# A change to a kernel

A Trainium2 kernel in raw Bass. Each change is traced through the code before it is run; then its result is given, and at the end why.

## The inputs

From the reference program:

~~~python
D_MODEL = 1024
BATCH = 1
SEQ = 256
DEPTH = 1
DEC_BATCH = 8
DEC_SEQ = 8
PAST_LEN = 2048
PAGE_SIZE = 128
SSD_D_INNER = D_MODEL
SSD_HEADDIM = 64
SSD_HEADS = SSD_D_INNER // SSD_HEADDIM
SSD_GROUPS = 2
SSD_STATE = 128
SSD_CONV = 4
SSD_CHUNK = 128
SSD_CONV_DIM = SSD_D_INNER + 2 * SSD_GROUPS * SSD_STATE
S5_WIDTH = D_MODEL
S5_GROUP = 16
S5_GROUPS = S5_WIDTH // S5_GROUP
S5_STATE = 64
IN_PROJ_SPLITS = (
    SSD_D_INNER,
    SSD_D_INNER + SSD_CONV_DIM,
    SSD_D_INNER + SSD_CONV_DIM + SSD_HEADS,
    SSD_D_INNER + SSD_CONV_DIM + SSD_HEADS + S5_WIDTH,
    SSD_D_INNER + SSD_CONV_DIM + SSD_HEADS + S5_WIDTH + D_MODEL,
)
IN_PROJ_DIM = SSD_D_INNER + SSD_CONV_DIM + SSD_HEADS + S5_WIDTH + 2 * D_MODEL
MEM_LEN = 256
MEM_HEADS = 4
MEM_HEAD_DIM = D_MODEL // MEM_HEADS
MOE_GROUPS = 4
MOE_EXPERTS_PER_GROUP = 8
MOE_TOP_K = 2
MOE_D_FF = D_MODEL // 2
NORM_EPS = 1e-6
kernel_name = 'hybrid_ssd_s5_memxattn_hmoe_step'
~~~

The reference program's inputs, by name, type and shape:

~~~text
x_prompt: float32 [1, 256, 1024]
x_sample: float32 [8, 8, 1024]
state_conv: float32 [1, 8, 3, 1536]
state_ssd: float32 [1, 8, 16, 64, 128]
state_s5_re: float32 [1, 8, 64, 64]
state_s5_im: float32 [1, 8, 64, 64]
cache_mem_k: float32 [1, 8, 256, 4, 256]
cache_mem_v: float32 [1, 8, 256, 4, 256]
mem_prompt: float32 [1, 256, 1024]
norm_mix_g: float32 [1, 1024]
w_in: float32 [1, 1024, 5648]
conv_w: float32 [1, 4, 1536]
conv_b: float32 [1, 1536]
ssd_dt_bias: float32 [1, 16]
ssd_a_log: float32 [1, 16]
ssd_d: float32 [1, 16]
ssd_norm_g: float32 [1, 1024]
w_ssd_branch: float32 [1, 1024, 1024]
s5_lambda_re: float32 [1, 64, 64]
s5_lambda_im: float32 [1, 64, 64]
s5_log_step: float32 [1, 64]
s5_b_re: float32 [1, 64, 64, 16]
s5_b_im: float32 [1, 64, 64, 16]
s5_c_re: float32 [1, 64, 16, 64]
s5_c_im: float32 [1, 64, 16, 64]
s5_d: float32 [1, 1024]
w_glu: float32 [1, 1024, 2048]
b_glu: float32 [1, 2048]
w_mix_out: float32 [1, 1024, 1024]
norm_mem_q_g: float32 [1, 1024]
norm_mem_kv_g: float32 [1, 1024]
w_mem_q: float32 [1, 1024, 1024]
w_mem_k: float32 [1, 1024, 1024]
w_mem_v: float32 [1, 1024, 1024]
w_mem_o: float32 [1, 1024, 1024]
norm_ffn_g: float32 [1, 1024]
w_router_group: float32 [1, 1024, 4]
b_router_group: float32 [1, 4]
w_router_expert: float32 [1, 1024, 32]
b_router_expert: float32 [1, 32]
w_exp_gate: float32 [1, 4, 8, 1024, 512]
w_exp_up: float32 [1, 4, 8, 1024, 512]
w_exp_down: float32 [1, 4, 8, 512, 1024]
norm_final_g: float32 [1024]
~~~

## The kernel

This version passes the check below. Parts that the changes do not touch are left out, as marked.

~~~python
from contextlib import ExitStack
import concourse.bass as bass
from concourse import mybir
F32 = mybir.dt.float32
F32R = mybir.dt.float32r
I32 = mybir.dt.int32
ACT = mybir.ActivationFunctionType
ALU = mybir.AluOpType
AX = mybir.AxisListType
P = 128
D = 1024
KT = D // P
NP, NS = 256, 64
T = NP + NS
NB, LS = 8, 8
ROWS = (128, 128, 64)
NC = 3
CD = 1536
CT = CD // P
HEADS, HD = 16, 64
# ... lines 21 to 23 left out
MEM, MH, MD = 256, 4, 256
# ... lines 25 to 40 left out
BLOCKS = (
# ... lines 42 to 49 left out
    + [("gv0", "w_glu", 0), ("gg0", "w_glu", D), ("gv1", "w_glu", BLK), ("gg1", "w_glu", D + BLK)]
# ... lines 51 to 54 left out
BIDX = {b[0]: n for n, b in enumerate(BLOCKS)}
FILL = (
    [("xbc", m) for m in range(CT)]
# ... lines 58 to 63 stand in the diff
    j += [f"m{c}{h}" for c in range(2) for h in range(2)]
    j += ["s5h", "cvs"]
    j += [f"u5{m}" for m in range(KT)]
    j += [f"bt{q}" for q in range(4)] + [f"ct{q}" for q in range(4)]
    for st in range(NST):
# ... lines 69 to 84 stand in the diff
    for h in range(2):
        j += [f"gv{m}" for m in range(4 * h, 4 * h + 4)] + [f"gg{m}" for m in range(4 * h, 4 * h + 4)]
    j += [f"mx{n}{c}" for n in range(2) for c in range(NC)]
# ... lines 88 to 92 left out
    for b in range(NB):
        j += [f"kt{b}{i}" for i in range(4)] + [f"sp{b}", f"ot{b}"]
# ... lines 95 to 103 left out
for _n, _k in (("u5", KT), ("xbc", CT), ("mk", KT), ("z", KT), ("ga", KT), ("sb", KT), ("gb", KT), ("q", KT)):
    for _i in range(_k // 4):
        LAST[f"{_n}{_i}"] = f"{_n}{4 * _i + 3}"
for _i in range(2):
    LAST[f"mv{_i}"] = f"mv{2 * _i + 1}"
# ... lines 109 to 121 stand in the diff
    with ctx:
        def sb(name, shape, dt=F32):
            return ctx.enter_context(nc.sbuf_tensor(name, shape, dt))
        def sem(name):
            return ctx.enter_context(nc.semaphore(name))
# ... lines 127 to 133 stand in the diff
        xsplit = rounded("xsplit", work_at + 4 * 9984, 2 * D)
        hsplit = rounded("hsplit", work_at + 4 * 14080, 4 * TOPF)
        slots = [ring[:, 4096 * i:4096 * (i + 1)] for i in range(RING)]
        def w(at, *dims):
            n = 1
            for d in dims:
                n *= d
            v = work[:, at:at + n]
            return view(v, dims)
        def r(at, *dims):
            n = 1
            for d in dims:
                n *= d
            at += STAT_SLOTS * 4096
            return view(ring[:, at:at + n], dims)
# ... lines 149 to 155 left out
        ones = sb("ones", [P, P])
        upto = sb("upto", [P, P])
        before = sb("before", [P, P])
        upto_s = sb("upto_s", [NS, NB, LS])
        same_s = sb("same_s", [NS, NB, LS])
# ... lines 161 to 172 left out
        wdt = sb("wdt", [P, KT, HEADS])
        wr = sb("wr", [P, KT, NG + NG * NE])
        rbias = sb("rbias", [P, NG + NG * NE])
        dtb = sb("dtb", [P, HEADS])
        alog = sb("alog", [P, HEADS])
# ... lines 178 to 194 left out
        def bank(job):
            return psum[BANK[job][0]]
        def got(eng, job):
            b, turn = BANK[job]
            eng.wait_ge(full[b], turn + 1)
        def done(eng, job):
            b, turn = BANK[job]
            eng.wait_ge(free[b], turn + 1)
        def emptied(ins, job):
            ins.then_inc(free[BANK[job][0]], 1)
        block = ctx.enter_context(nc.Block())
        xt = r(0, NC, D)
        hnT = w(0, KT, T)
        u5T = w(2560, KT, T)
        kT = w(5120, KT, MEM)
# ... lines 210 to 244 left out
        kout = w(13056, 2, D)
        s5out = w(15104, 6, P)
        ncout = w(16128, CD)
# ... lines 248 to 269 stand in the diff
        mrg = w(15616, KT, T)
        thB = w(9216, KT, T)
        val = w(11776, 4, T)
        th = [w(18176 + 320 * i, T) for i in range(2)]
        h = w(20300, NC, D)
        hn = w(17920, D)
        hn2T = w(0, KT, T)
        qT = w(2560, KT, T)
        kv = [w(9216, 2, 2, D), view(slots[5], (2, 2, D))]
# ... lines 279 to 317 left out
        def keep_last(act, st):
# ... lines 319 to 321 left out
            act.activation(v[:, :, 1:9, st], sbuf[st % 3][:, :, NP:T].rearrange("p r (b l) -> p r b l", b=NB)[:, :, :, LS - 1],
                           ACT.Copy).then_inc(s["sl"], 1)
        @block.sync
        def _(sp):
            sp.dma_start(xt[:, 0:2, :], a["x_prompt"][0].rearrange("(c p) d -> p c d", p=P)).then_inc(s["ld_x"], 16)
            sp.dma_start(xt[0:NS, 2, :], a["x_sample"].rearrange("b l d -> (b l) d")).then_inc(s["ld_x"], 16)
            def load_block(n):
                name, weight, c0 = BLOCKS[n]
                if n >= STAT_SLOTS:
                    got(sp, LAST[BLOCKS[n - STAT_SLOTS][0]])
                sp.dma_start(slots[n % STAT_SLOTS].rearrange("p (k n) -> p k n", k=KT), wblock(weight, c0)).then_inc(
# ... lines 333 to 335 left out
            sp.dma_start(memraw, a["mem_prompt"][0].rearrange("(c p) d -> p c d", p=P)).then_inc(s["ld_mem"], 16)
            for n in range(2, BIDX["ga0"] + 1):
                load_block(n)
# ... lines 339 to 348 stand in the diff
                    sp.wait_ge(s["yn"], KT)
                    sp.dma_start(h[:, 0:2, :], a["x_prompt"][0].rearrange("(c p) d -> p c d", p=P)).then_inc(s["ld_h"], 16)
# ... lines 351 to 357 stand in the diff
                for i, name in enumerate(("cache_mem_k", "cache_mem_v")):
                    sp.dma_start(kv[b % 2][:, i], a[name][0, b].rearrange("(c p) h d -> p c (h d)", p=P)).then_inc(
                        s[f"ld_kv{b % 2}"], 16)
            for n in range(len(BLOCKS) - STAT_SLOTS, len(BLOCKS)):
                got(sp, LAST[BLOCKS[n][0]])
            sp.wait_ge(s["ob_full"], NB)
            for name, v in (("chunk_done", CD0), ("lo", LO0), ("hh", 2), ("hthi", 1), ("htlo", 1), ("y_free", 1), ("xlo", 1),
                            ("sc_free", 1)):
                sp.sem_inc(s[name], v)
            npass = load_passes(sp)
            with sp.Fori(0, npass) as rr:
                with sp.Fori(0, NG) as g:
                    for two in range(NE // 2):
                        for pos, (x, part, half) in enumerate(CHUNKS):
                            n = (rr * NG + g) * GCH + two * NCH + pos
                            slot, ex = pos % RAW, 2 * two + x
                            sp.wait_ge(s["lo"], n + 1)
# ... lines 375 to 380 left out
            sp.wait_ge(s["fin"], 1)
            sp.dma_start(gfin, a["norm_final_g"].rearrange("(a d) -> a d", a=1).to_broadcast([P, D])).then_inc(s["ld_fin"], 16)
        @block.gpsimd
        def _(pool):
            n = [0]
            def q(ins):
                n[0] += 1
                ins.then_inc(s["pool"], 1)
                pool.wait_ge(s["pool"], n[0])
# ... lines 390 to 457 left out
            pool.dma_start(o["mv"][0, 0].rearrange("(c p) a d -> p c (a d)", p=P), vm).then_inc(s["out_v"], 16)
            done(pool, "ko11")
            done(pool, "ko10")
            pool.dma_start(o["mk"][0, 0].rearrange("(c p) a d -> p c (a d)", p=P), kout).then_inc(s["out_k"], 16)
            done(pool, "s5o1")
            done(pool, "s5o0")
            for ri, part in enumerate(("re", "im")):
                pool.dma_start(o[part + "p"].rearrange("l b (s h) n -> (l b s) (h n)", h=2),
                               s5out[0:NST, ri]).then_inc(s["out_s5"], 16)
                for k in range(2):
                    pool.dma_start(o[part + "s"].rearrange("l b (s h) n -> (l b s) (h n)", h=2)[P * k:P * (k + 1)],
                                   s5out[:, 2 + 2 * ri + k]).then_inc(s["out_s5"], 16)
            done(pool, "nc2")
            done(pool, "nc1")
            pool.dma_start(o["cvp"].rearrange("l b t n -> (l b t) n"), ncout[0:3]).then_inc(s["out_cv"], 16)
# ... lines 473 to 479 stand in the diff
                pool.wait_ge(s["fy"], c + 1)
                if c < 2:
# ... lines 482 to 489 stand in the diff
            n = [0]
            def q(ins):
                n[0] += 1
                ins.then_inc(s["act"], 1)
                act.wait_ge(s["act"], n[0])
            def rows(dst, src, sem_):
                act.dma_start(dst, src).then_inc(s[sem_], 16)
            for at, name in ((V_MIX, "norm_mix_g"), (V_SSD, "ssd_norm_g"), (V_Q, "norm_mem_q_g"), (V_KV, "norm_mem_kv_g"),
                             (V_FFN, "norm_ffn_g"), (V_D5, "s5_d"), (V_GLU, "b_glu")):
                k = a[name].shape[1] // P
                rows(vecrow[at:at + k], a[name][0].rearrange("(k p) -> k p", p=P), "ld_par")
            rows(vecrow[V_CW:V_CB], a["conv_w"][0].rearrange("t (k p) -> (t k) p", p=P), "ld_par")
            rows(vecrow[V_CB:124], a["conv_b"][0].rearrange("(k p) -> k p", p=P), "ld_par")
            rows(lamrow[0:NST, 0], a["s5_lambda_re"][0].rearrange("(s h) n -> s (h n)", h=2), "ld_par")
            rows(lamrow[0:NST, 1], a["s5_lambda_im"][0].rearrange("(s h) n -> s (h n)", h=2), "ld_par")
# ... lines 505 to 520 left out
            def root(use, k=5):
                act.wait_ge(s["var"], use + 1)
                q(act.activation(rs0[:, 0:k], var[:, 0:k], ACT.Ln))
                act.activation(rs0[:, 0:k], rs0[:, 0:k], ACT.Exp, scale=-0.5).then_inc(s["rs0"], 1)
            act.wait_ge(s["consts"], 1)
            act.wait_ge(s["ld_x"], 32)
# ... lines 527 to 530 left out
            act.wait_ge(s["ld_mem"], 16)
# ... lines 532 to 536 left out
            act.activation(s5p[:, 0], lam[:, 2 * NST:3 * NST], ACT.Exp).then_inc(s["s5c"], 1)
            act.wait_ge(s["s5w"], 2)
            act.activation(s5p[:, 3], s5p[:, 1], ACT.Exp).then_inc(s["s5c"], 1)
# ... lines 540 to 554 left out
            def fill_evac(kind, m):
                job = f"{kind}{m}"
                got(act, job)
                if kind == "xbc":
                    if m >= 2:
                        act.wait_ge(s["convout"], m - 1)
                    dst = cvin[m % 2]
# ... lines 562 to 566 left out
                else:
                    emptied(act.activation(vm[:, m % 2, BLK * (m // 2):BLK * (m // 2 + 1)], bank(job)[:, :], ACT.Copy), job)
            def conv_silu(m):
                act.wait_ge(s["convout"], m + 1)
# ... lines 571 to 573 left out
                act.activation(xcT[:, m, NP:T].rearrange("p (b l) -> p b l", b=NB), src, ACT.Silu).then_inc(s["xc"], 1)
            act.wait_ge(s["inj"], 1)
            for st in range(NST):
# ... lines 577 to 579 left out
                act.activation(rm[st % 2], start[:, :], ACT.Copy, scale=s5p[:, 3, st:st + 1])
                emptied(act.activation(ub[st % 2][:, 0], bank(f"bu{st}r")[:, 0:T], ACT.Copy), f"bu{st}r")
                got(act, f"bu{st}i")
# ... lines 583 to 599 stand in the diff
            emptied(act.activation(s5out[:, 2:6].rearrange("p a n -> p (a n)"), bank("s5o1")[:, :], ACT.Copy), "s5o1")
# ... lines 601 to 613 stand in the diff
            act.activation(etot, tot, ACT.Exp).then_inc(s["etot"], 1)
            emptied(act.activation(ecs[:, :, P:192], bank("ecs")[:, :].rearrange("p (t l) -> p t l", t=KT), ACT.Exp), "ecs")
            for i in range(2):
                got(act, f"ecp{i}")
                emptied(act.activation(ecs[:, 4 * i:4 * i + 4, 0:P], bank(f"ecp{i}")[:, :].rearrange("p (t l) -> p t l", t=4),
                                       ACT.Exp), f"ecp{i}")
            for c in range(NC):
                R = ROWS[c]
                got(act, f"tb{c}")
                emptied(act.activation(btok[0:R, c].rearrange("p g n -> p (g n)"), bank(f"tb{c}")[0:R, 0:256], ACT.Copy), f"tb{c}")
                got(act, f"cb{c}")
                emptied(act.activation(cbT[0:R, c, :, 0:R], bank(f"cb{c}")[0:R, 0:2 * P].rearrange(
                    "p (g l) -> p g l", g=2)[:, :, 0:R], ACT.Copy), f"cb{c}")
# ... lines 627 to 646 stand in the diff
                                       ACT.Copy), f"hl{i}")
            for m in range(KT):
                got(act, f"z{m}")
# ... lines 650 to 652 left out
            for m in range(KT):
                act.wait_ge(s["y_done"], m + 1)
                act.activation(ysq[:, m], y[:, m], ACT.Square).then_inc(s["ysq"], 1)
            done(act, "ssy")
            q(act.activation(yr0, yv, ACT.Ln))
            act.activation(yr0, yr0, ACT.Exp, scale=-0.5).then_inc(s["yr"], 1)
            act.wait_ge(s["out_cv"], 32)
            act.wait_ge(s["out_s5"], 96)
            for m in range(KT):
                got(act, f"ga{m}")
                emptied(act.activation(mrg[:, m], bank(f"ga{m}")[:, 0:T], ACT.Tanh, scale=0.5), f"ga{m}")
            for m in range(KT):
                got(act, f"gb{m}")
                emptied(act.activation(thB[:, m], bank(f"gb{m}")[:, 0:T], ACT.Tanh, scale=0.5), f"gb{m}")
            for m in range(KT):
                if m % 4 == 0:
                    if m:
                        act.wait_ge(s["glu_used"], m)
                    for k in range(m, m + 4):
                        got(act, f"gv{k}")
                        emptied(act.activation(val[:, k - m], bank(f"gv{k}")[:, 0:T], ACT.Identity,
                                               bias=vec[:, V_GLU + k:V_GLU + k + 1]), f"gv{k}")
# ... lines 675 to 697 left out
            for b in range(NB):
# ... lines 699 to 706 left out
                act.activation(pr, psum[6][:, 0:MEM], ACT.Exp, bias=att[:, 0:1], accum_out=att[:, 1:2]).then_inc(s["pexp"], 1)
# ... lines 708 to 717 left out
            act.activation(rt[:, 2, :, 0:NG], rt[:, 1, :, 0:NG], ACT.Exp).then_inc(s["rt_e"], 1)
            act.wait_ge(s["rt_a"], 2)
            act.activation(rt[:, 12, :, 0:1], rt[:, 11, :, 0:1], ACT.Exp).then_inc(s["rt_e"], 1)
            npass = load_passes(act)
            with act.Fori(0, npass) as rr:
# ... lines 723 to 726 left out
                for g in range(NG):
                    act.wait_ge(s["gx_full"], rr * 13 + KT + g + 1)
                    act.activation(pgT[:, g], psum[(KT + g) % 4][:, 0:T], ACT.Copy).then_inc(s["gx_free"], 1)
                act.wait_ge(s["gx_full"], rr * 13 + 13)
                act.activation(cg[:, :], psum[0][:, 0:NG * NE], ACT.Copy).then_inc(s["gx_free"], 1)
                with act.Fori(0, NG) as g:
# ... lines 733 to 735 left out
                    act.activation(xhi, xg[:, bass.ds(g, 1)].rearrange("p g k l -> p (g k) l"), ACT.Copy).then_inc(s["xhi"], 1)
                    for two in range(NE // 2):
# ... lines 738 to 741 left out
                        def ht(x):
                            act.wait_ge(s["t_full"], (rr * NG + g) * NE + 2 * two + x + 1)
                            act.activation(hthi[x].rearrange("p j n -> p (j n)"), psum[4][:, :], ACT.Copy).then_inc(s["hthi"], 1)
                        for pos in range(NCH):
                            act.wait_ge(raw_in[pos % RAW], ((rr * NG + g) * (GCH // RAW) + two * (NCH // RAW) + pos // RAW + 1) * 16)
                            act.wait_ge(s["chunk_done"], b2 + pos - PAIR + 1 + CD0)
                            act.activation(whi[pos % PAIR], raw[pos % RAW], ACT.Copy).then_inc(s["hi"], 1)
# ... lines 749 to 759 left out
        def _(pe):
            at = [0]
            def take(job):
                assert PLAN[at[0]] == job, (PLAN[at[0]], job)
                at[0] += 1
                b, turn = BANK[job]
                if turn:
                    pe.wait_ge(free[b], turn)
                return psum[b]
            def end(ins, job):
                ins.then_inc(full[BANK[job][0]], 1)
            def tr(out, in_, rows=P):
                return nc.tensor.transpose(out, in_, ident[0:rows, 0:rows])
# ... lines 773 to 794 left out
            pe.wait_ge(s["ld_par"], 16 * 13)
# ... lines 796 to 808 left out
            pe.wait_ge(s["ld_s5"], 16 * 7)
# ... lines 810 to 822 left out
            for t_, src in (("bt", bx), ("ct", cx)):
                pe.wait_ge(s["bx"] if t_ == "bt" else s["cx"], 1)
                for i in range(4):
# ... lines 826 to 831 left out
                    end(ins, f"{t_}{i}")
# ... lines 833 to 838 left out
            def s5_out(st):
# ... lines 840 to 843 left out
                    pe.wait_ge(s["y5_free"], ft - 1)
                for ri in range(2):
# ... lines 846 to 851 stand in the diff
                    b = take(f"bu{st}{c}")
                    end(nc.tensor.matmul(b[:, 0:T], bT[32 * i:32 * i + 32, ft, ri], u5T[32 * i:32 * i + 32, ft],
                                         start=True, stop=True), f"bu{st}{c}")
                if st < len(FILL):
                    kind, m = FILL[st]
                    if kind == "xbc":
                        proj("xbc", m, hnT, T)
                    elif kind == "mk":
                        proj("mk", m, mnT, MEM)
                    else:
# ... lines 862 to 878 stand in the diff
                ins = tr(b[0:NST, P * ri:P * (ri + 1)], sl[:, ri, 0:NST])
            end(ins, "s5o0")
            b = take("s5o1")
            for ri in range(2):
                for k in range(2):
                    ins = tr(b[:, P * (2 * ri + k):P * (2 * ri + k + 1)], sl[:, ri, NST + P * k:NST + P * (k + 1)])
            end(ins, "s5o1")
            pe.wait_ge(s["convout"], CT)
            for i in range(3):
                b = take(f"nc{i}")
# ... lines 889 to 914 stand in the diff
            b = take("ecs")
            for hd in range(HEADS):
                t, q_ = hd // 2, 64 * (hd % 2)
                ins = cum_rows(b[q_:q_ + 64, NS * t:NS * (t + 1)], 2, hd, HD)
            end(ins, "ecs")
            for i in range(2):
                b = take(f"ecp{i}")
# ... lines 922 to 924 left out
                end(ins, f"ecp{i}")
            pe.wait_ge(s["xc"], CT)
            for c in range(NC):
                R, c0 = ROWS[c], P * c
                for i in range(2):
                    b = take(f"tr{c}{i}")
                    for j in range(4):
                        ins = tr(b[0:R, P * j:P * (j + 1)], xcT[:, 4 * i + j, c0:c0 + R])
                    end(ins, f"tr{c}{i}")
                b = take(f"tb{c}")
                for g in range(2):
                    ins = tr(b[0:R, P * g:P * (g + 1)], xcT[:, 8 + g, c0:c0 + R])
                end(ins, f"tb{c}")
                b = take(f"cb{c}")
                for g in range(2):
                    ins = nc.tensor.matmul(b[0:R, P * g:P * g + R], xcT[:, 8 + g, c0:c0 + R], xcT[:, 10 + g, c0:c0 + R],
                                           start=True, stop=True)
                end(ins, f"cb{c}")
            done(pe, "tr21")
            done(pe, "tb2")
# ... lines 945 to 974 stand in the diff
                    done(pe, f"h0{t}b")
                    for k in range(NB):
                        ins = nc.tensor.matmul(b[:, P + LS * k:P + LS * (k + 1)], h0T[:, k],
                                               xcT[:, 10 + g, NP + LS * k:NP + LS * (k + 1)], start=True, stop=True)
                    end(ins, f"yx{t}")
                    pe.wait_ge(s["bblk"], 1)
                    for hf, k in (("a", 0), ("b", 4)):
                        b = take(f"ns{t}{hf}")
                        end(nc.tensor.matmul(b[:, :], wx[0:NS, 2, P * t:P * (t + 1)], bblk[0:NS, g, k:k + 4],
                                             start=True, stop=True), f"ns{t}{hf}")
            for g in range(2):
                b = take(f"s1{g}")
                end(nc.tensor.matmul(b[:, :], btok[:, 1, g], wx[:, 1, 512 * g:512 * g + 512], start=True, stop=True), f"s1{g}")
# ... lines 988 to 1205 left out
        def _(dve):
            n = [0]
            def q(ins):
                n[0] += 1
                ins.then_inc(s["dve"], 1)
                dve.wait_ge(s["dve"], n[0])
            TT, TS, STT = dve.tensor_tensor, dve.tensor_scalar, dve.scalar_tensor_tensor
            def root(use, k=5):
                TS(var[:, 0:k], ss[:, 0:k], 1.0 / D, EPS, ALU.mult, ALU.add).then_inc(s["var"], 1)
# ... lines 1215 to 1221 left out
            dve.wait_ge(s["ld_par"], 16 * 13)
# ... lines 1223 to 1226 left out
            dve.tensor_copy(ddrow[0:KT].rearrange("p (h n) -> p h n", h=2),
                            dd8[0:KT].unsqueeze(2).to_broadcast([KT, 2, 64])).then_inc(s["rows"], 1)
# ... lines 1229 to 1232 left out
            TS(hglu[:, :], vec[:, V_GLU + KT:V_GLU + 2 * KT], 0.5, None, ALU.mult).then_inc(s["s5w"], 1)
            dve.wait_ge(s["ss"], 5)
            root(0)
            for i, (kind, c) in enumerate([("x", c) for c in range(NC)] + [("m", c) for c in range(2)]):
# ... lines 1237 to 1241 left out
                TS(xn[i % 2][0:R], src, rs[0:R, i:i + 1], None, ALU.mult).then_inc(s["xn"], 1)
                dst, v0 = (hnT, V_MIX) if kind == "x" else (mnT, V_KV)
# ... lines 1244 to 1263 left out
            TS(redc, redc, PI, -PI, ALU.min, ALU.max).then_inc(s["s5w"], 1)
# ... lines 1265 to 1291 left out
            dve.wait_ge(s["ld_s5"], 16 * 7)
# ... lines 1293 to 1320 left out
            def conv(m):
# ... lines 1322 to 1324 left out
                if m >= 2:
                    dve.wait_ge(s["xc"], m - 1)
# ... lines 1327 to 1333 left out
                dve.tensor_copy(last3[:, m, 3:27].rearrange("p (b t) -> p b t", b=NB),
                                vi[:, 259:347].rearrange("p (b l) -> p b l", b=NB)[:, :, 8:11]).then_inc(s["convout"], 1)
# ... lines 1336 to 1339 left out
            for st in range(NST):
# ... lines 1341 to 1351 left out
                q(TT(m1[:, 1], m1[:, 1], m2[:, 0], ALU.subtract))
# ... lines 1353 to 1357 left out
                    ins = dve.tensor_tensor_scan(wb[st % 2][:, ri], rm[st % 2], m1[:, ri], 0.0, ALU.mult, ALU.add)
                    ins.then_inc(s["scan"], 1)
                if 1 <= st <= CT:
# ... lines 1361 to 1388 stand in the diff
            dve.wait_ge(s["sl"], NST)
            for c in range(NC):
                R = ROWS[c]
                for i in range(2):
                    job = f"tr{c}{i}"
# ... lines 1394 to 1396 left out
                    TT(xdt[0:R, c, cols].rearrange("p (n d) -> p n d", n=8), src,
                       dt_[0:R, c, hs].unsqueeze(2).to_broadcast([R, 8, HD]), ALU.mult)
                    emptied(TT(wx[0:R, c, cols].rearrange("p (n d) -> p n d", n=8), src,
                               wend[0:R, c, hs].unsqueeze(2).to_broadcast([R, 8, HD]), ALU.mult), job)
            done(dve, "tb2")
            for g in range(2):
                ins = TT(bblk[0:NS, g], btok[0:NS, 2, g].unsqueeze(1).to_broadcast([NS, NB, P]),
                         same_s[:, :, 0:1].to_broadcast([NS, NB, P]), ALU.mult)
            ins.then_inc(s["bblk"], 1)
            done(dve, "cb2")
            done(dve, "ecp1")
            done(dve, "s01")
# ... lines 1409 to 1435 stand in the diff
                                op0=ALU.mult, op1=ALU.add), f"yi{t}")
                    got(dve, f"yx{t}")
                    emptied(TT(ytmp, ecs[:, t], bank(f"yx{t}")[:, 0:192], ALU.mult), f"yx{t}")
                    done(dve, f"yx{t}")
                    q(TT(y[:, t, P:T], y[:, t, P:T], ytmp, ALU.add))
# ... lines 1441 to 1449 stand in the diff
                     etot[:, 1, 8 * g:8 * g + 8].unsqueeze(2).to_broadcast([P, 8, HD]), ALU.mult))
                got(dve, f"s1{g}")
                emptied(TT(hl[:, cols], hl[:, cols], bank(f"s1{g}")[:, :], ALU.add), f"s1{g}")
# ... lines 1453 to 1456 left out
            emptied(TS(yv, bank("ssy")[:, 0:T], 1.0 / D, EPS, ALU.mult, ALU.add), "ssy")
# ... lines 1458 to 1460 left out
            q(TS(yr1, yr1, -0.5, 1.5, ALU.mult, ALU.add))
# ... lines 1462 to 1471 left out
            for m in range(KT):
# ... lines 1473 to 1476 left out
                STT(out=mrg[:, m], in0=v, scalar=0.5, in1=mrg[:, m], op0=ALU.mult, op1=ALU.add).then_inc(s["glu_used"], 1)
            dve.wait_ge(s["ld_h"], 32)
# ... lines 1479 to 1484 left out
            def norm(kind, use, gain, dst):
                dve.wait_ge(s["ss"], 5 + 3 * use)
                root(use, 3)
                for c in range(NC):
# ... lines 1489 to 1491 left out
                    TS((hn if kind == "hq" else tn[:, c])[0:R], h[0:R, c], rs[0:R, c:c + 1], None, ALU.mult).then_inc(s["hn2"], 1)
# ... lines 1493 to 1499 left out
            def minus_max(src):
                q(dve.reduce_max(att[:, 3:4], src, AX.X))
                TS(att[:, 0:1], att[:, 3:4], -1.0, None, ALU.mult).then_inc(s["nmax"], 1)
# ... lines 1503 to 1515 left out
            for b in range(NB):
# ... lines 1517 to 1529 left out
                TS(oS, psum[7][:, 0:MD], att[:, 2:3], None, ALU.mult).then_inc(s["osb"], 1)
# ... lines 1531 to 1562 left out
            TT(rt[:, 1, :, 0:NG], lgG, wide(top(0), NG), ALU.subtract).then_inc(s["rt_a"], 1)
# ... lines 1564 to 1569 left out
            TT(top(11), top(14), top(9), ALU.subtract).then_inc(s["rt_a"], 1)
# ... lines 1571 to 1592 left out
            with dve.Fori(0, npass) as rr:
# ... lines 1594 to 1597 left out
                with dve.Fori(0, NG) as g:
# ... lines 1599 to 1602 left out
                    TT(xlo, xg[:, bass.ds(g, 1)].rearrange("p g k l -> p (g k) l"), xhi.bitcast(F32), ALU.subtract).then_inc(
                        s["xlo"], 1)
                    for two in range(NE // 2):
# ... lines 1606 to 1611 left out
                        def ht(x):
                            dve.wait_ge(s["hthi"], e2 + x + 2)
                            TT(htlo[x].rearrange("p j n -> p (j n)"), psum[4][:, :],
                               hthi[x].rearrange("p j n -> p (j n)").bitcast(F32), ALU.subtract).then_inc(s["htlo"], 1)
                        for pos in range(NCH):
# ... lines 1617 to 1621 left out
                            TT(wlo[pos % PAIR], raw[pos % RAW], whi[pos % PAIR].bitcast(F32), ALU.subtract).then_inc(s["lo"], 1)
# ... lines 1623 to 1642 left out
                TS(rg[:, :, :], rg[:, :, :], float(P), None, ALU.subtract).then_inc(s["rgdec"], 1)
                dve.wait_ge(s["rgdec"], rr + 1)
            q(TS(rs1[:, 0:1], rs[:, 0:1], 1.0, None, ALU.mult))
            TS(rs1[:, 0:1], rs[:, 0:1], 1.0, None, ALU.mult).then_inc(s["fin"], 1)
            dve.wait_ge(s["ss"], 14)
            root(3, 3)
            dve.wait_ge(s["ld_fin"], 16)
            for c in range(NC):
                R = ROWS[c]
                if c >= 2:
                    dve.wait_ge(s["out_y0"], 16)
# ... lines 1654 to 1684 left out
~~~

## The check

Each version is built for the chip and then run in the instruction-level simulator with its race detector on. The run must end, and the outputs must be finite and agree with the reference within bounds. A version can fail by a data race, a semaphore race, a deadlock, NaN or inf, wrong values, a read of memory that it has not written, or a refusal by the build. The simulator fills memory that was never written with NaN and refuses most reads of bytes that still belong to an earlier tile.

## Change 1, to the kernel above

~~~diff
--- before.py
+++ after.py
@@ -58,6 +58,7 @@
     + [("mk", m) for m in range(KT)]
     + [("mv", 2 * n + c) for n in range(2) for c in range(2)]
 )
+LATE = {24: ["ko00", "ko01"], 25: ["ko10", "ko11"], 26: ["dtT"], 27: ["dt3"], 29: ["cs"]}
 def plan():
     j = ["par"]
     j += [f"x{c}{h}" for c in range(NC) for h in range(2)]
@@ -69,16 +70,21 @@
         j += [f"bu{st}r", f"bu{st}i"]
         if st < len(FILL):
             j.append(f"{FILL[st][0]}{FILL[st][1]}")
-    j += [f"ko{m}{h}" for m in range(2) for h in range(2)]
+        j += LATE.get(st, [])
     j += ["s5o0", "s5o1"] + [f"nc{q}" for q in range(3)]
-    j += ["dtT", "dt3", "cs", "ecs"] + [f"ecp{q}" for q in range(2)]
+    j += ["ecs"] + [f"ecp{q}" for q in range(2)]
     for c in range(NC):
         j += [f"tr{c}0", f"tr{c}1", f"tb{c}", f"cb{c}"]
     j += ["s00", "s01"]
+    j += [f"csb0{c}" for c in range(NC)] + ["h00a", "h00b"]
     for q in range(4):
-        j += [f"csb{q}{c}" for c in range(NC)]
+        if q < 3:
+            j += [f"csb{q + 1}{c}" for c in range(NC)]
         for t in (2 * q, 2 * q + 1):
-            j += [f"h0{t}a", f"h0{t}b", f"yi{t}", f"yx{t}", f"ns{t}a", f"ns{t}b"]
+            j.append(f"yi{t}")
+            if t < KT - 1:
+                j += [f"h0{t + 1}a", f"h0{t + 1}b"]
+            j += [f"yx{t}", f"ns{t}a", f"ns{t}b"]
     j += ["s10", "s11", "hl0", "hl1"]
     j += [f"z{m}" for m in range(KT)] + ["ssy"]
     j += [f"ga{m}" for m in range(KT)] + [f"sb{m}" for m in range(KT)] + [f"gb{m}" for m in range(KT)]
@@ -109,13 +115,13 @@
     LAST[f"gv{_i}"], LAST[f"gg{_i}"] = f"gv{4 * _i + 3}", f"gg{4 * _i + 3}"
     LAST[f"mx{_i}"], LAST[f"o{_i}"] = f"mx{_i}{NC - 1}", f"o{_i}{NC - 1}"
 SEMS = (
-    "ld_par ld_x ld_mem ld_small ld_s5 ld_st ld_kv0 ld_kv1 ld_h ld_fin "
+    "ld_par ld_x ld_mem ld_small ld_s5 ld_st0 ld_st1 ld_st2 ld_st3 ld_kv0 ld_kv1 ld_h ld_fin "
     "dve act pool consts rows ss var rs0 xn s5w s5c s5par bx cx inj "
     "tab_ready tab_used scan s5rot sl y5_full y5_free convout xc "
     "dtx sp_e dt_ready cs_in wdec etot bblk csd csm mt y_done ysq yr yn glu_used "
     "hn2 nmax pexp sb_full ob_full osb zeroed rt_a rt_e rt_oh npass "
     "fin_y pg gx_full gx_free xhi xlo chunk_done hi lo sil hh t_full hthi htlo y_free sc_full sc_free rgdec fin fy "
-    "out_v out_k out_s5 out_cv out_st out_hl out_y0 out_y1 out_y2"
+    "out_v out_k out_s5 out_cv out_st0 out_st1 out_st2 out_st3 out_hl out_y0 out_y1 out_y2"
 ).split()
 def layer(nc, a, o):
     ctx = ExitStack()
@@ -127,7 +133,7 @@
         ring_at = (nc.sbuf_base + 31) // 32 * 32
         ring = sb("ring", [P, RING * 4096])
         work_at = (nc.sbuf_base + 31) // 32 * 32
-        work = sb("work", [P, 23400])
+        work = sb("work", [P, 23500])
         def rounded(name, at, cols):
             return nc.alloc_sbuf_tensor_at(name, [P, cols], F32R, offset=at)
         wsplit = rounded("wsplit", ring_at, PAIR * 2 * CH)
@@ -248,22 +254,21 @@
         xdt = r(0, NC, D)
         wx = r(3072, NC, D)
         bblk = r(6144, 2, NB, P)
-        h0 = r(8192, NB, P)
+        hbuf = [r(8192, NB, P), r(10240, NB, P), w(15616, NB, P), w(16640, NB, P)]
         h0T = r(9216, NB, P)
-        nst = r(10240, NB, P)
         s0T = r(11264, D)
-        hl = r(10240, D)
-        hlo = r(9216, KT, P)
+        hl = r(8192, D)
+        hlo = r(10240, KT, P)
         y = w(13056, KT, T)
         ecs = w(17664, KT, 192)
         btok = w(19200, NC, 2, P)
         cbT = w(19968, NC, 2, P)
-        dm = [w(20736 + 512 * i, 4, P) for i in range(4)]
-        ytmp = w(22784, 192)
+        dm = [[w(20736 + 1280 * i, 4, P), w(21248 + 1280 * i, 4, P), w(21760 + 1280 * i, 4, NS)] for i in range(2)]
+        ytmp = w(23300, 192)
         dsm = sb("dsm", [P, 12, NC, HEADS])
         dtx, dte, dtl, dtm, dt_, dtA, csk, tot, wend, etot = (dsm[:, i] for i in range(10))
         anegb = dsm[:, 10, 0]
-        dtS = w(23000, T)
+        dtS = r(10240, T)
         zs = [w(20736 + 320 * i, T) for i in range(2)]
         ysq = w(9216, KT, T)
         yv, yr0, yr1, rb = (w(21376 + 320 * i, T) for i in range(4))
@@ -339,10 +344,13 @@
             sp.wait_ge(s["y5_full"], NST)
             done(sp, "s5o1")
             for t in range(KT):
-                if t:
-                    got(sp, f"h0{t - 1}b")
-                    done(sp, f"ns{t - 1}b")
-                sp.dma_start(h0, a["state_ssd"][0].rearrange("b (t h) p n -> t (h p) b n", h=2)[t]).then_inc(s["ld_st"], 16)
+                if t == 2:
+                    sp.wait_ge(s["out_s5"], 96)
+                    sp.wait_ge(s["out_cv"], 32)
+                if t >= 4:
+                    sp.wait_ge(s[f"out_st{t % 4}"], 16 * (t // 4))
+                sp.dma_start(hbuf[t % 4], a["state_ssd"][0].rearrange("b (t h) p n -> t (h p) b n", h=2)[t]).then_inc(
+                    s[f"ld_st{t % 4}"], 16)
             for n in range(BIDX["ga1"], len(BLOCKS)):
                 load_block(n)
                 if BLOCKS[n][0] == "gb1":
@@ -351,7 +359,8 @@
                     sp.dma_start(h[0:NS, 2, :], a["x_sample"].rearrange("b l d -> (b l) d")).then_inc(s["ld_h"], 16)
             sp.wait_ge(s["glu_used"], KT)
             sp.wait_ge(s["out_hl"], 16)
-            sp.wait_ge(s["out_st"], 16 * KT)
+            for i in range(4):
+                sp.wait_ge(s[f"out_st{i}"], 32)
             for b in range(NB):
                 if b >= 2:
                     sp.wait_ge(s["ob_full"], b - 1)
@@ -473,7 +482,8 @@
             pool.dma_start(o["cvs"].rearrange("l b t n -> (l b t) n"), ncout[3:27]).then_inc(s["out_cv"], 16)
             for t in range(KT):
                 done(pool, f"ns{t}b")
-                pool.dma_start(o["ssds"][0].rearrange("b (t h) p n -> t (h p) b n", h=2)[t], nst).then_inc(s["out_st"], 16)
+                pool.dma_start(o["ssds"][0].rearrange("b (t h) p n -> t (h p) b n", h=2)[t], hbuf[t % 4]).then_inc(
+                    s[f"out_st{t % 4}"], 16)
             done(pool, "hl1")
             pool.dma_start(o["ssdp"][0, 0].rearrange("(t h) p n -> (h p) t n", h=2), hlo).then_inc(s["out_hl"], 16)
             for c in range(NC):
@@ -482,8 +492,8 @@
                     pool.dma_start(o["yp"][0, P * c:P * (c + 1)], fy[c % 2]).then_inc(s[f"out_y{c}"], 16)
                 else:
                     pool.dma_start(o["ys"].rearrange("b l d -> (b l) d"), fy[c % 2][0:NS]).then_inc(s["out_y2"], 16)
-            for name, v in (("out_v", 16), ("out_k", 16), ("out_s5", 96), ("out_cv", 32), ("out_st", 16 * KT),
-                            ("out_hl", 16), ("out_y0", 16), ("out_y1", 16), ("out_y2", 16)):
+            for name, v in (("out_v", 16), ("out_k", 16), ("out_s5", 96), ("out_cv", 32), ("out_hl", 16), ("out_st0", 32),
+                            ("out_st1", 32), ("out_st2", 32), ("out_st3", 32), ("out_y0", 16), ("out_y1", 16), ("out_y2", 16)):
                 pool.wait_ge(s[name], v)
         @block.scalar
         def _(act):
@@ -583,17 +593,28 @@
                 emptied(act.activation(ub[st % 2][:, 1], bank(f"bu{st}i")[:, 0:T], ACT.Copy), f"bu{st}i")
                 if st < len(FILL):
                     fill_evac(*FILL[st])
+                if st in (24, 25):
+                    for hf in range(2):
+                        job = f"ko{st - 24}{hf}"
+                        got(act, job)
+                        emptied(act.activation(kout[:, st - 24, 512 * hf:512 * hf + 512], bank(job)[:, :], ACT.Copy), job)
+                if st == 26:
+                    act.wait_ge(s["convout"], CT)
+                    act.wait_ge(s["xc"], CT)
+                    got(act, "dtT")
+                    emptied(act.activation(dtS[0:HEADS], bank("dtT")[0:HEADS, 0:T], ACT.Copy), "dtT")
+                if st == 28:
+                    act.wait_ge(s["ld_small"], 16 * 7)
+                    act.activation(anegb, alog[:, :], ACT.Exp).then_inc(s["sp_e"], 1)
+                    act.wait_ge(s["dtx"], 1)
+                    q(act.activation(dtl, dte, ACT.Exp))
+                    act.activation(dtl, dtl, ACT.Ln, bias=1.0).then_inc(s["sp_e"], 1)
                 if 1 <= st <= CT:
                     conv_silu(st - 1)
                 if st >= 2:
                     keep_last(act, st - 2)
             keep_last(act, NST - 2)
             keep_last(act, NST - 1)
-            for m in range(2):
-                for hf in range(2):
-                    job = f"ko{m}{hf}"
-                    got(act, job)
-                    emptied(act.activation(kout[:, m, 512 * hf:512 * hf + 512], bank(job)[:, :], ACT.Copy), job)
             got(act, "s5o0")
             emptied(act.activation(s5out[0:NST, 0:2].rearrange("p a n -> p (a n)"), bank("s5o0")[0:NST, 0:256], ACT.Copy), "s5o0")
             got(act, "s5o1")
@@ -601,13 +622,6 @@
             for i in range(3):
                 got(act, f"nc{i}")
                 emptied(act.activation(ncout[0:27, 512 * i:512 * i + 512], bank(f"nc{i}")[0:27, :], ACT.Copy), f"nc{i}")
-            got(act, "dtT")
-            emptied(act.activation(dtS[0:HEADS], bank("dtT")[0:HEADS, 0:T], ACT.Copy), "dtT")
-            act.wait_ge(s["ld_small"], 16 * 7)
-            act.activation(anegb, alog[:, :], ACT.Exp).then_inc(s["sp_e"], 1)
-            act.wait_ge(s["dtx"], 1)
-            q(act.activation(dtl, dte, ACT.Exp))
-            act.activation(dtl, dtl, ACT.Ln, bias=1.0).then_inc(s["sp_e"], 1)
             got(act, "ecs")
             act.wait_ge(s["cs_in"], 1)
             act.activation(wend, dtl, ACT.Exp).then_inc(s["wdec"], 1)
@@ -627,20 +641,23 @@
             for g in range(2):
                 got(act, f"s0{g}")
                 emptied(act.activation(s0T[:, 512 * g:512 * g + 512], bank(f"s0{g}")[:, :], ACT.Copy), f"s0{g}")
+            def decay(i):
+                for c in range(NC):
+                    act.wait_ge(s["csd"], 3 * i + c + 1)
+                    d_ = dm[i % 2][c][0:ROWS[c]]
+                    act.activation(d_, d_, ACT.Exp).then_inc(s["csm"], 1)
+            decay(0)
             for i in range(4):
-                for c in range(NC):
-                    R, k = ROWS[c], (3 * i + c)
-                    act.wait_ge(s["csd"], k + 1)
-                    d_ = dm[k % 4][0:R, :, 0:R]
-                    act.activation(d_, d_, ACT.Exp).then_inc(s["csm"], 1)
                 for t in (2 * i, 2 * i + 1):
+                    if t % 2 and i < 3:
+                        decay(i + 1)
                     if t:
                         got(act, f"yx{t - 1}")
                     for hf, k in (("a", 0), ("b", 4)):
                         got(act, f"h0{t}{hf}")
                         emptied(act.activation(h0T[:, k:k + 4].rearrange("p b n -> p (b n)"), bank(f"h0{t}{hf}")[:, :],
                                                ACT.Copy), f"h0{t}{hf}")
-            got(act, f"yx{KT - 1}")
+            act.wait_ge(s["out_st1"], 32)
             for i in range(2):
                 got(act, f"hl{i}")
                 emptied(act.activation(hlo[:, 4 * i:4 * i + 4].rearrange("p t n -> p (t n)"), bank(f"hl{i}")[:, :],
@@ -846,6 +863,8 @@
                     ins = nc.tensor.matmul(yb[32 * i:32 * i + 32, 0:T], cT[:, ft, ri, 32 * i:32 * i + 32],
                                            sbuf[st % 3][:, ri], start=(ri == 0), stop=(ri == 1))
                 ins.then_inc(s["y5_full"], 1)
+            up = [upto[:, :], upto[:, :], upto_s[:, :, :].rearrange("p b l -> p (b l)")]
+            al = [ones[:, :], ones[:, :], same_s[:, :, :].rearrange("p b l -> p (b l)")]
             for st in range(NST):
                 ft, i = st // 4, st % 4
                 for ri, c in enumerate("ri"):
@@ -862,17 +881,40 @@
                         if m % 2 == 0:
                             have(f"mv{m // 2}")
                         proj_tok(f"mv{m}", f"mv{m // 2}", mnT, m % 2, P)
+                if st in (24, 25):
+                    done(pe, "mk7")
+                    m = st - 24
+                    for hf in range(2):
+                        b = take(f"ko{m}{hf}")
+                        for j in range(4):
+                            ins = tr(b[:, P * j:P * (j + 1)], kT[:, 4 * hf + j, P * m:P * (m + 1)])
+                        end(ins, f"ko{m}{hf}")
+                if st == 26:
+                    b = take("dtT")
+                    pe.wait_ge(s["ld_small"], 16 * 7)
+                    for k in range(KT):
+                        ins = nc.tensor.matmul(b[0:HEADS, 0:T], wdt[:, k], hnT[:, k], start=(k == 0), stop=(k == KT - 1))
+                    end(ins, "dtT")
+                if st == 27:
+                    b = take("dt3")
+                    done(pe, "dtT")
+                    for c in range(NC):
+                        R = ROWS[c]
+                        ins = tr(b[0:R, HEADS * c:HEADS * (c + 1)], dtS[0:HEADS, P * c:P * c + R], HEADS)
+                    end(ins, "dt3")
+                if st == 29:
+                    b = take("cs")
+                    pe.wait_ge(s["dt_ready"], 1)
+                    for c in range(NC):
+                        R = ROWS[c]
+                        nc.tensor.matmul(b[0:R, HEADS * c:HEADS * (c + 1)], up[c], dtA[0:R, c], start=True, stop=True)
+                        ins = nc.tensor.matmul(b[0:R, 48 + HEADS * c:48 + HEADS * (c + 1)], al[c], dtA[0:R, c],
+                                               start=True, stop=True)
+                    end(ins, "cs")
                 if st >= 2:
                     s5_out(st - 2)
             s5_out(NST - 2)
             s5_out(NST - 1)
-            done(pe, "mk7")
-            for m in range(2):
-                for hf in range(2):
-                    b = take(f"ko{m}{hf}")
-                    for j in range(4):
-                        ins = tr(b[:, P * j:P * (j + 1)], kT[:, 4 * hf + j, P * m:P * (m + 1)])
-                    end(ins, f"ko{m}{hf}")
             pe.wait_ge(s["sl"], NST)
             b = take("s5o0")
             for ri in range(2):
@@ -889,26 +931,6 @@
                 for j in range(4):
                     ins = tr(b[0:27, P * j:P * (j + 1)], last3[:, 4 * i + j])
                 end(ins, f"nc{i}")
-            b = take("dtT")
-            pe.wait_ge(s["ld_small"], 16 * 7)
-            for k in range(KT):
-                ins = nc.tensor.matmul(b[0:HEADS, 0:T], wdt[:, k], hnT[:, k], start=(k == 0), stop=(k == KT - 1))
-            end(ins, "dtT")
-            b = take("dt3")
-            done(pe, "dtT")
-            for c in range(NC):
-                R = ROWS[c]
-                ins = tr(b[0:R, HEADS * c:HEADS * (c + 1)], dtS[0:HEADS, P * c:P * c + R], HEADS)
-            end(ins, "dt3")
-            up = [upto[:, :], upto[:, :], upto_s[:, :, :].rearrange("p b l -> p (b l)")]
-            al = [ones[:, :], ones[:, :], same_s[:, :, :].rearrange("p b l -> p (b l)")]
-            b = take("cs")
-            pe.wait_ge(s["dt_ready"], 1)
-            for c in range(NC):
-                R = ROWS[c]
-                nc.tensor.matmul(b[0:R, HEADS * c:HEADS * (c + 1)], up[c], dtA[0:R, c], start=True, stop=True)
-                ins = nc.tensor.matmul(b[0:R, 48 + HEADS * c:48 + HEADS * (c + 1)], al[c], dtA[0:R, c], start=True, stop=True)
-            end(ins, "cs")
             def cum_rows(out, c, head, M):
                 R = ROWS[c]
                 return nc.tensor.matmul(out, dtA[0:R, c, head:head + 1].to_broadcast([R, M]), up[c], start=True, stop=True)
@@ -945,30 +967,38 @@
             for g in range(2):
                 b = take(f"s0{g}")
                 end(nc.tensor.matmul(b[:, :], btok[:, 0, g], wx[:, 0, 512 * g:512 * g + 512], start=True, stop=True), f"s0{g}")
-            for i in range(4):
-                g = i // 2
+            def decays(i):
                 for c in range(NC):
                     R = ROWS[c]
                     b = take(f"csb{i}{c}")
                     for j in range(4):
                         ins = cum_rows(b[0:R, P * j:P * j + R], c, 4 * i + j, R)
                     end(ins, f"csb{i}{c}")
+            def old_states(t):
+                pe.wait_ge(s[f"ld_st{t % 4}"], 16 * (t // 4 + 1))
+                for hf, k in (("a", 0), ("b", 4)):
+                    b = take(f"h0{t}{hf}")
+                    for j in range(4):
+                        ins = tr(b[:, P * j:P * (j + 1)], hbuf[t % 4][:, k + j])
+                    end(ins, f"h0{t}{hf}")
+            decays(0)
+            old_states(0)
+            for i in range(4):
+                g = i // 2
+                if i < 3:
+                    decays(i + 1)
                 for t in (2 * i, 2 * i + 1):
-                    pe.wait_ge(s["ld_st"], 16 * (t + 1))
-                    for hf, k in (("a", 0), ("b", 4)):
-                        b = take(f"h0{t}{hf}")
-                        for j in range(4):
-                            ins = tr(b[:, P * j:P * (j + 1)], h0[:, k + j])
-                        end(ins, f"h0{t}{hf}")
                     b = take(f"yi{t}")
                     pe.wait_ge(s["mt"], 3 * i + 3)
                     for c in range(NC):
-                        R, mt = ROWS[c], dm[(3 * i + c) % 4]
+                        R, mt = ROWS[c], dm[i % 2][c]
                         for q_ in range(2):
                             hd = 2 * t + q_
                             ins = nc.tensor.matmul(b[64 * q_:64 * q_ + 64, P * c:P * c + R], xdt[0:R, c, HD * hd:HD * (hd + 1)],
                                                    mt[0:R, hd % 4, 0:R], start=True, stop=True)
                     end(ins, f"yi{t}")
+                    if t < KT - 1:
+                        old_states(t + 1)
                     b = take(f"yx{t}")
                     done(pe, "s01")
                     nc.tensor.matmul(b[:, 0:P], s0T[:, P * t:P * (t + 1)], xcT[:, 10 + g, P:2 * P], start=True, stop=True)
@@ -1361,28 +1391,31 @@
                     conv(st - 1)
                 if st % 4 == 2 and st > 4:
                     y5_read(st // 4 - 1)
+                if st == 27:
+                    got(dve, "dt3")
+                    dve.wait_ge(s["ld_small"], 16 * 7)
+                    TT(dtx[:, 0:2], bank("dt3")[:, 0:32].rearrange("p (c n) -> p c n", c=2),
+                       dtb[:, :].unsqueeze(1).to_broadcast([P, 2, HEADS]), ALU.add)
+                    emptied(TT(dtx[0:NS, 2], bank("dt3")[0:NS, 32:48], dtb[0:NS, :], ALU.add), "dt3")
+                    done(dve, "dt3")
+                    q(TS(dtm, dtx, -1.0, None, ALU.mult))
+                    TT(dte, dtx, dtm, ALU.min).then_inc(s["dtx"], 1)
+                if st == 28:
+                    dve.wait_ge(s["dtx"], 1)
+                    q(TS(dtm, dtx, 0.0, None, ALU.max))
+                    dve.wait_ge(s["sp_e"], 2)
+                    q(TT(dt_, dtm, dtl, ALU.add))
+                    STT(out=dtA, in0=dt_, scalar=-1.0, in1=anegb.unsqueeze(1).to_broadcast([P, NC, HEADS]),
+                        op0=ALU.mult, op1=ALU.mult).then_inc(s["dt_ready"], 1)
+                if st == 29:
+                    got(dve, "cs")
+                    for dst, c0 in ((csk, 0), (tot, 48)):
+                        dve.tensor_copy(dst[:, 0:2], bank("cs")[:, c0:c0 + 32].rearrange("p (c n) -> p c n", c=2))
+                        ins = dve.tensor_copy(dst[0:NS, 2], bank("cs")[0:NS, c0 + 32:c0 + 48])
+                    emptied(ins, "cs")
+                    done(dve, "cs")
+                    TT(dtl, tot, csk, ALU.subtract).then_inc(s["cs_in"], 1)
             y5_read(KT - 1)
-            got(dve, "dt3")
-            dve.wait_ge(s["ld_small"], 16 * 7)
-            TT(dtx[:, 0:2], bank("dt3")[:, 0:32].rearrange("p (c n) -> p c n", c=2),
-               dtb[:, :].unsqueeze(1).to_broadcast([P, 2, HEADS]), ALU.add)
-            emptied(TT(dtx[0:NS, 2], bank("dt3")[0:NS, 32:48], dtb[0:NS, :], ALU.add), "dt3")
-            done(dve, "dt3")
-            q(TS(dtm, dtx, -1.0, None, ALU.mult))
-            TT(dte, dtx, dtm, ALU.min).then_inc(s["dtx"], 1)
-            dve.wait_ge(s["dtx"], 1)
-            q(TS(dtm, dtx, 0.0, None, ALU.max))
-            dve.wait_ge(s["sp_e"], 2)
-            q(TT(dt_, dtm, dtl, ALU.add))
-            STT(out=dtA, in0=dt_, scalar=-1.0, in1=anegb.unsqueeze(1).to_broadcast([P, NC, HEADS]),
-                op0=ALU.mult, op1=ALU.mult).then_inc(s["dt_ready"], 1)
-            got(dve, "cs")
-            for dst, c0 in ((csk, 0), (tot, 48)):
-                dve.tensor_copy(dst[:, 0:2], bank("cs")[:, c0:c0 + 32].rearrange("p (c n) -> p c n", c=2))
-                ins = dve.tensor_copy(dst[0:NS, 2], bank("cs")[0:NS, c0 + 32:c0 + 48])
-            emptied(ins, "cs")
-            done(dve, "cs")
-            TT(dtl, tot, csk, ALU.subtract).then_inc(s["cs_in"], 1)
             dve.wait_ge(s["wdec"], 1)
             q(TT(wend, wend, dt_, ALU.mult))
             dve.wait_ge(s["s5rot"], NST)
@@ -1409,27 +1442,30 @@
             dve.wait_ge(s["out_k"], 16)
             dve.wait_ge(s["out_s5"], 96)
             dve.wait_ge(s["etot"], 1)
-            for i in range(4):
-                g = i // 2
+            def gaps(i):
                 for c in range(NC):
-                    R, k = ROWS[c], 3 * i + c
-                    job, d_ = f"csb{i}{c}", dm[(3 * i + c) % 4][0:R, :, 0:R]
+                    R, job, d_ = ROWS[c], f"csb{i}{c}", dm[i % 2][c][0:ROWS[c]]
                     got(dve, job)
+                    if i >= 2:
+                        got(dve, f"yi{2 * i - 3}")
                     emptied(TT(d_, bank(job)[0:R, :].rearrange("p (n l) -> p n l", n=4)[:, :, 0:R],
                                csk[0:R, c, 4 * i:4 * i + 4].unsqueeze(2).to_broadcast([R, 4, R]), ALU.subtract), job)
                     done(dve, job)
                     mask = neg[:, :] if c < 2 else neg_s[:, :, :].rearrange("p b l -> p (b l)")
                     TT(d_, d_, mask.unsqueeze(1).to_broadcast([R, 4, R]), ALU.add).then_inc(s["csd"], 1)
+            gaps(0)
+            for i in range(4):
+                g = i // 2
                 for c in range(NC):
-                    R, k = ROWS[c], 3 * i + c
-                    d_ = dm[k % 4][0:R, :, 0:R]
-                    dve.wait_ge(s["csm"], k + 1)
+                    R, d_ = ROWS[c], dm[i % 2][c][0:ROWS[c]]
+                    dve.wait_ge(s["csm"], 3 * i + c + 1)
                     TT(d_, d_, cbT[0:R, c, g, 0:R].unsqueeze(1).to_broadcast([R, 4, R]), ALU.mult).then_inc(s["mt"], 1)
+                if i < 3:
+                    gaps(i + 1)
                 for t in (2 * i, 2 * i + 1):
-                    dve.wait_ge(s["ld_st"], 16 * (t + 1))
-                    if t:
-                        dve.wait_ge(s["out_st"], 16 * t)
-                    q(TT(nst, h0, ecs[:, t, P:192].rearrange("p (b l) -> p b l", b=NB)[:, :, LS - 1:LS].to_broadcast([P, NB, P]),
+                    hb = hbuf[t % 4]
+                    got(dve, f"h0{t}b")
+                    q(TT(hb, hb, ecs[:, t, P:192].rearrange("p (b l) -> p b l", b=NB)[:, :, LS - 1:LS].to_broadcast([P, NB, P]),
                          ALU.mult))
                     got(dve, f"yi{t}")
                     emptied(STT(out=y[:, t], in0=xcT[:, t], scalar=lam[:, 96 + t:97 + t], in1=bank(f"yi{t}")[:, 0:T],
@@ -1441,9 +1477,9 @@
                     for hf, k in (("a", 0), ("b", 4)):
                         job = f"ns{t}{hf}"
                         got(dve, job)
-                        emptied(TT(nst[:, k:k + 4], nst[:, k:k + 4], bank(job)[:, :].rearrange("p (b n) -> p b n", b=4),
+                        emptied(TT(hb[:, k:k + 4], hb[:, k:k + 4], bank(job)[:, :].rearrange("p (b n) -> p b n", b=4),
                                    ALU.add), job)
-            dve.wait_ge(s["out_st"], 16 * KT)
+            dve.wait_ge(s["out_st0"], 32)
             for g in range(2):
                 cols = slice(512 * g, 512 * g + 512)
                 q(TT(hl[:, cols].rearrange("p (n d) -> p n d", n=8), s0T[:, cols].rearrange("p (n d) -> p n d", n=8),
~~~

### Trace

1. Hunks in order.
- `LATE` and `plan()`: `ko`, `dtT`, `dt3`, `cs` move into S5 steps 24 to 29; `csb` and `h0` jobs run one step ahead.
- `SEMS`: `ld_st` and `out_st` split into four each.
- `work` grows from 23400 to 23500.
- Layout: `hbuf` at r8192, r10240, w15616, w16640; `hl` r8192; `hlo` r10240; `dm` two sets of three; `ytmp` w23300; `dtS` r10240.
- SP: state loads into `hbuf[t % 4]`, new waits.
- Pool: stores from `hbuf[t % 4]`, final waits.
- ACT: `ko`, `dtT`, softplus moved; `decay(i)`; `got(act, yx7)` replaced by `out_st1 >= 32`.
- PE: moved blocks, `decays`, `old_states`.
- DVE: moved dt blocks, `gaps(i)`, in-place update of `hb`, `out_st0 >= 32`.

2. Does the PE order match the plan? In the S5 loop PE takes `bu`, fill, then the late job, as `LATE.get(st)` lists. `FILL` has 12 + 8 + 4 = 24 entries, so steps 24 to 29 carry no fill; `s5_out` calls no printed `take`. SSD part: `csb00..02`, `h00a/b`, then per i `csb{i+1}`, `yi{t}`, `h0{t+1}`, `yx{t}`, `ns{t}`. The assertion in `take` holds.

3. Layout, in columns.
- `hbuf[0]` r8192–9216, `h0T` r9216–10240, `hbuf[1]` r10240–11264, `s0T` from r11264: disjoint.
- `hbuf[2]` w15616–16640, `hbuf[3]` w16640–17664; `y` is 13056 + 2560 = 15616, `ecs` starts at 17664: they fit between.
- `dm[0]`: 20736, 21248, 21760–22016; `dm[1]`: 22016, 22528, 23040–23296; `cbT` ends at 19968 + 768 = 20736. `ytmp` 23300–23492, inside 23500.
- `dm[.][2][0:64]` is [64, 4, 64], matching R = 64.

4. Do loads 2 and 3 overwrite live data? w15616–17664 holds the tail of `s5out` (15104–15872) and `ncout` (16128–17664). At t == 2 SP waits `out_s5 >= 96` (six DMAs) and `out_cv >= 32` (two DMAs), the full counts. S5 users of that range end before `y5_full`, `s5o1` or `nc` jobs as far as printed; their addresses are left out.

5. State ring by hand.
- t = 0: `ld_st0` 16; PE waits 16·(0+1); DVE `got(h00b)`, then multiplies `hb` in place, after PE's transposes have read it.
- t = 4: SP waits `out_st0 >= 16`, the store of tile 0; PE waits `ld_st0 >= 32`.
- t = 7: `out_st3 >= 16`, then `ld_st3` 32.
- Pool stores after `done(ns{t}b)`, DVE's last add. Each semaphore has one DMA in flight, because the second load needs the first store and the second store needs the second load.
- `hl` over `hbuf[0]` waits `out_st0 >= 32` (tile 4); `hlo` over `hbuf[1]` waits `out_st1 >= 32` (tile 5). `h0T` is no longer reused by `hlo`, so the removed `got(yx7)` guarded nothing that remains.

6. `dtS` at r10240–10560, written at step 26 by ACT. ACT waits `convout >= 12` and `xc >= 12` first, which points to conv buffers in that range; the S5-phase map of the ring is left out. PE reads it after `done(pe, "dtT")`. The load into `hbuf[1]` follows `done(sp, "s5o1")`, and PE issues `s5o1` after `dt3`; the Trainium skill's TensorE page states that matmuls complete in program order, which closes it.

7. Moved dt chain. ACT step 26 feeds PE step 27, DVE step 27 (`dtx`), ACT step 28 (`sp_e` 2), DVE step 28 (`dt_ready`), PE step 29, DVE step 29 (`cs_in`). Each wait points to the same or an earlier step. `dtl` is rewritten at step 29 after the read in `q(TT(dt_, dtm, dtl))`. `kout` w13056–15104 is now written at steps 24 and 25; earlier users of that range are left out. Pool's early `out_k` store waits `done(ko11)`, `done(ko10)`.

8. `dm` reuse. `gaps(2)` writes `dm[0]` after `got(yi1)`, the last PE reader of set 0; `gaps(3)` after `got(yi3)`. Counts: `csd` and `csm` reach 3i + c + 1 in order; `mt >= 3i + 3`. Cycle check at i = 0: ACT `decay(1)` needs `gaps(1)`, which needs `csb1*`, issued by PE before `yi0`. `yx1` needs ACT's `h01b`, behind `decay(1)`, already possible. The bank map is left out; with rotation over several banks, `h01a` held until `decay(1)` blocks no earlier job. No cycle appears.

9. Who writes w15616–17664 after the SSD part? `mrg = w(15616, KT, T)` spans 15616–18176 and so covers `hbuf[2]` and `hbuf[3]`. ACT writes it in `act.activation(mrg[:, m], bank(f"ga{m}")...)`, after `out_cv >= 32` and `out_s5 >= 96`, the waits for the previous owners. `mrg[:, 0]` is 15616–15936, inside `hbuf[2]`; `mrg[:, 4]` is 16896–17216, inside `hbuf[3]`.

10. Is that write ordered after the stores of tiles 6 and 7? Pool reads `hbuf[2]` for t = 6 (`out_st2` to 32) and `hbuf[3]` for t = 7 (`out_st3` to 32).
- ACT's printed waits: `out_st1 >= 32` (tile 5), `hl`, `z`, `y_done`, `done(ssy)`, `out_cv`, `out_s5`, `got(ga{m})`.
- DVE's: `out_st0 >= 32` (tile 4) only.
- PE's `ga` jobs wait on weight loads. `ga0` is loaded before the state loop; `ga1` is issued after SP's last state wait, `out_st3 >= 16` (tile 3).
- SP's `out_st{i} >= 32` comes after `glu_used >= KT`, which follows the `mrg` writes.
- Pool's waits on all four are at the kernel's end.
The Trainium skill's DMA page says only the full semaphore count shows completion, and tile 5's store is issued before those of tiles 6 and 7, so its count says nothing on tiles 6 and 7. The diff replaces every `out_st` use and names `out_st2`, `out_st3` only in SP's and Pool's lines; an unchanged hidden line cannot name the new semaphores. The old `out_st >= 16 * KT` on DVE counted all eight stores; its replacement counts two. The ACT write to `mrg[:, 0]` and the DMA read of `hbuf[2]` have no chain between them.

11. Other later reuse. `hl` and `hlo` are closed in step 5. `zs` and `yv` overlap `dm`, whose readers finish before the `z` jobs on PE. Weight slots use `n % STAT_SLOTS`, below the r region.

12. Weighing. Build, plan and counts hold, and no cycle shows. The missing order in step 10 exists on every schedule, although the stores likely end long before the tanh, so values could be right; the race detector judges ordering. The unseen owners under `dtS` and `kout` could raise an earlier fault, likely also a race. The forecast is a data race between ACT's write of `mrg` and Pool's store from `hbuf[2]`.

Verdict before the run: it fails with a data race (chance of passing: 10 in 100).

### Result

The version failed with a data race.

~~~text
RaceCondition: Single-core race (core 0)
WRITE(work) without proper synchronization with prior op READ(work) that updates out_st2 to 32, but this WRITE only waited on out_st2 >= 16. The prior op is SDMA packets on SWDGE queue 0 (qPoolDynamic) engines 0,1,2,3,4,5,6,7,8,9,10,11,12,13,14,15 (#16 on engine 0).
Prior Instruction I-1261 :  PL DMACopy wait:S[free3]>=34 out=[dt.float32@out_ssds_dram_set+98304:[[128, 128], [131072, 8], [1, 128]]] in=[dt.float32@work_set+15616:[[23500, 128], [128, 8], [1, 128]]] queue=qPoolDynamic mode=Copy oob_is_err=True cce_op=AluOpType.bypass single_packet=False ant_dge_precooked=False  update:S[out_st2]+=16
Current Instruction I-1932 : ACT Activation wait:S[full3]>=37 out=[dt.float32@work_set+15616:[[23500, 128], [1, 320]]] in=[dt.float32@bank3_set:[[512, 128], [1, 320]], 0, 0.5, 0] func=ActivationFunctionType.Tanh  update:S[free3]++1
~~~

## Trying a fix

Step 10 found this fault. The prior operation is Pool's store of tile 6 from column 15616 (`out_st2` to 32); the current one is ACT's Tanh into `mrg[:, 0]`, ordered only after 16. ACT must wait for both last stores, since `mrg` also covers `hbuf[3]`.

~~~diff
--- before.py
+++ after.py
@@ -676,4 +676,6 @@
             act.wait_ge(s["out_cv"], 32)
             act.wait_ge(s["out_s5"], 96)
+            act.wait_ge(s["out_st2"], 32)
+            act.wait_ge(s["out_st3"], 32)
             for m in range(KT):
                 got(act, f"ga{m}")
~~~

Each of the two semaphores counts two stores, so 32 means that tiles 6 and 7 have been read in full before the first `mrg` write. Those stores need only DVE's `ns7b` addition, which precedes `y_done`, so no cycle arises. Tiles 4 and 5 already have waits. The remaining risk is a second race that the first one hid, in left-out lines; it looks small, because the run had reached the gate phase. Chance of passing: 85 in 100.

The patched version passed the check.

The run confirms that waits on both last stores remove the reported race and leave no deadlock in the simulator; it was not run on a chip. The patch cures the fault. The first tanh can no longer overlap those stores. `out_st3` could be awaited later, since `mrg[:, 3]` (16576–16896) first meets `hbuf[3]`. In the forecast, "need only DVE's `ns7b` addition" omits Pool's earlier waits, such as `done(pool, "nc1")`; "precedes `y_done`" guesses at left-out lines.

## Why change 1 failed

The Trainium skill's DMA page gives the rule: only the full semaphore increment shows that a DMA has finished; an earlier tile's store is issued first, so its count says nothing about a later tile's store. Before the change, as far as the layout is printed, these columns held the tail of `s5out` and `ncout` ahead of `mrg`, and ACT's waits on `out_s5` and `out_cv` protected them.

On a chip a late store could carry `mrg` values into `o["ssds"]`; whether the timing ever allows this is not run.

The trace in hindsight. Steps 9 and 10 decided it, and both hold. The `hbuf[3]` overlap in step 9 was not reported by the run; the patched version adds a wait for it, which no run tested alone. Steps 4, 6, 7 and 8 rested on left-out lines: the S5 addresses, the earlier owners under `dtS` and `kout`, and the bank map. The patched version keeps those lines and shows no race or deadlock in the simulator, which settles the doubts of step 12 for the check only.

To carry over. When a change places a DMA source buffer on scratch columns that a later tensor also uses, list every later writer of that range and confirm that it is ordered, by its own wait or through another engine's, after the full count of the last store from the new buffer. Waits kept from the previous owners of the range do not cover it.
